# A change to a kernel

A Trainium2 kernel in raw Bass. Each change is traced through the code before it is run; then its result is given, and at the end why.

## The inputs

From the reference program:

~~~python
D_MODEL = 1024
BATCH = 1
SEQ = 256
DEPTH = 1
CONV_CH = 512
CONV_WIDTH = 31
N_HEADS = 8
HEAD_DIM = 64
ATTN_W = N_HEADS * HEAD_DIM
MOBA_BLOCK = 256
MOBA_TOPK = 3
Q_CHUNK = 128
N_EXPERTS = 32
TOP_K = 4
D_FF = D_MODEL
SWIGLU_LIMIT = 7.0
SWIGLU_ALPHA = 1.702
MOE_ROWS = 256
N_IN = 2 * CONV_CH + 3 * ATTN_W + 2 * D_MODEL
EPS = 1e-6
kernel_name = "hybrid_conformer_moba_moe_block"
_drawn_inputs = setup_inputs
def setup_inputs(seed: int = 0) -> dict:
    key = jax.random.key(seed)
    ks = jax.random.split(key, 20)
    L, D, C, A, E, F = DEPTH, D_MODEL, CONV_CH, ATTN_W, N_EXPERTS, D_FF
    n = jax.random.normal
    f32 = jnp.float32
    return {
        "x": n(ks[0], (BATCH, SEQ, D), f32),
        "norm1_g": 1.0 + 0.01 * n(ks[1], (L, D), f32),
        "w_in": n(ks[2], (L, D, N_IN), f32) * D ** -0.5,
        "b_gates": 0.01 * n(ks[3], (L, 2 * D), f32),
        "conv_dw": n(ks[4], (L, CONV_WIDTH, C), f32) * CONV_WIDTH ** -0.5,
        "conv_dw_b": 0.01 * n(ks[5], (L, C), f32),
        "conv_ln_g": 1.0 + 0.01 * n(ks[6], (L, C), f32),
        "conv_ln_b": 0.01 * n(ks[7], (L, C), f32),
        "w_conv_out": n(ks[8], (L, C, D), f32) * C ** -0.5,
        "q_norm_g": 1.0 + 0.01 * n(ks[9], (L, HEAD_DIM), f32),
        "k_norm_g": 1.0 + 0.01 * n(ks[10], (L, HEAD_DIM), f32),
        "w_attn_out": n(ks[11], (L, A, D), f32) * A ** -0.5,
        "w_out": n(ks[12], (L, D, D), f32) * D ** -0.5,
        "norm2_g": 1.0 + 0.01 * n(ks[13], (L, D), f32),
        "w_router": n(ks[14], (L, D, E), f32) * D ** -0.5,
        "b_router": 0.01 * n(ks[15], (L, E), f32),
        "w_up_gate": n(ks[16], (L, E, D, 2 * F), f32) * D ** -0.5,
        "b_up_gate": 0.01 * n(ks[17], (L, E, 2 * F), f32),
        "w_down": n(ks[18], (L, E, F, D), f32) * F ** -0.5,
        "b_down": 0.01 * n(ks[19], (L, E, D), f32),
    }
def setup_inputs(seed=0):
    import zlib
    import numpy as np
    out = dict(_drawn_inputs(seed))
    spreads = {}
    factors = {'norm1_g': 2.987,
     'b_gates': 8.0,
     'conv_dw_b': 8.72,
     'conv_ln_g': 68.217,
     'conv_ln_b': 76.35,
     'q_norm_g': 22.674,
     'k_norm_g': 8.0,
     'b_router': 10.332,
     'b_up_gate': 25.768,
     'b_down': 95.153,
     'norm2_g': 12.052}
    for name, (base, spread) in spreads.items():
        noise = np.random.default_rng([zlib.crc32(name.encode()), seed]).standard_normal(out[name].shape)
        drawn = base * np.exp(spread * noise) if base else spread * noise
        out[name] = __import__('jax').numpy.asarray(drawn.astype(out[name].dtype))
    for name, factor in factors.items():
        out[name] = (out[name] * factor).astype(out[name].dtype)
    return out
~~~

## The kernel

This version passes the check below. Parts that the changes do not touch are left out, as marked.

~~~python
import concourse.bass as bass
from concourse import mybir
from contextlib import ExitStack
F32 = mybir.dt.float32
F32R = mybir.dt.float32r
I32 = mybir.dt.int32
U32 = mybir.dt.uint32
ALU = mybir.AluOpType
ACT = mybir.ActivationFunctionType
AX = mybir.AxisListType
P = 128
T = 256
MT = T // P
D = 1024
KD = D // P
CC = 512
KC = CC // P
TAPS = 31
HEADS = 8
HD = 64
E = 32
TOPK = 4
FF = 1024
LIMIT = 7.0
ALPHA = 1.702
EPS = 1e-6
SLOTS = 32
REP = P // SLOTS
WIDE = 64
MAX_TILES = T // SLOTS
ITEMS = TOPK * T // SLOTS + E
T_FIRST, T_EXPERT, T_TILE, T_ORDER = 0, E + 1, E + 1 + ITEMS, E + 1 + 2 * ITEMS
TABLE = T_ORDER + E
WIDE_FIRST, WIDE_EVERY = 7, 4
GROUPS = 9
UPS = 4
DOWNS = 2
DOWNK = KD // DOWNS
UPK = KD // UPS
FAR = 1e30
def hybrid_block(nc, x, norm1_g, w_in, b_gates, conv_dw, conv_dw_b, conv_ln_g, conv_ln_b, w_conv_out,
# ... lines 42 to 44 left out
    with ctx:
        def sb(name, shape, dt=F32):
            return ctx.enter_context(nc.sbuf_tensor(name, shape, dt))
        def sem(name):
            return ctx.enter_context(nc.semaphore(name))
        def sb_placed(name, columns):
            t = sb(name, [P, columns])
            return t, nc.sbuf_base - 4 * columns
        UP_EVEN, EVEN_AT = sb_placed("up_even", KD * 2 * FF)
        UP_ODD, ODD_AT = sb_placed("up_odd", KD * 2 * FF)
        DOWN_EVEN, DOWN_AT = sb_placed("down_even", KD * D)
        DOWN_ODD, ODD_DOWN_AT = sb_placed("down_odd", KD * D)
        up = [r[:, :].rearrange("p (k n) -> p k n", k=KD) for r in (UP_EVEN, UP_ODD)]
        down = [r[:, :].rearrange("p (k n) -> p k n", k=KD) for r in (DOWN_EVEN, DOWN_ODD)]
        REG_U, REG_E = DOWN_ODD[:, 0:2048], DOWN_ODD[:, 4096:8192]
        E_AT = ODD_DOWN_AT + 4 * 4096
        REG_H = sb("reg_h", [P, 2048])
        REG_M = sb("reg_m", [P, 1280])
        REG_R = sb("reg_r", [P, 1152])
        slots = [REG_E, DOWN_EVEN[:, 0:4096], DOWN_EVEN[:, 4096:8192]]
        def part(name, at, column, n):
            return nc.alloc_sbuf_tensor_at(name, [P, n], F32R, offset=at + 4 * column)
# ... lines 67 to 74 left out
        def tmp(at, n, **kw):
            v = UP_ODD[:, at:at + n]
            return v.rearrange("p (a b) -> p a b", **kw) if kw else v
# ... lines 78 to 94 left out
        hx = REG_H[:, :].rearrange("p (m d) -> p m d", m=MT)
        uT = REG_U.rearrange("p (k t) -> p k t", k=KD)
        mixT = uT
        u2T = uT
        def features(m):
            return hx[:, m, :].rearrange("t (f k) -> t k f", k=KD)
        rows = REG_R[0:30, 512:640]
# ... lines 102 to 105 left out
        eqg = REG_R[:, 768:1024].rearrange("p (m j e) -> p m j e", m=MT, j=TOPK)
        trow = REG_R[0:1, 1088:1088 + ITEMS]
        past = REG_R[0:E, 1024:1024 + ITEMS]
        ACT_AC = REG_M[:, 0:512]
        ACT_A, ACT_C = ACT_AC[0:64, :], ACT_AC[64:P, :]
        YR = REG_M[:, 768:1280]
        actT = REG_R[:, 896:1152].rearrange("p (r s) -> p r s", r=4)
        XT = REG_R[:, 0:KD * SLOTS].rearrange("p (j c) -> p j c", j=2)
        XS = REG_R[:, KD * SLOTS:2 * KD * SLOTS]
        hot = REG_R[:, 512:512 + MT * SLOTS].rearrange("p (m s) -> p m s", m=MT)
        hotg = REG_R[:, 640:896].rearrange("p (m s) -> p m s", m=MT)
        outs = UP_EVEN[:, 0:2048].rearrange("p (m d) -> p m d", m=MT)
# ... lines 118 to 120 left out
        ident = sb("ident", [P, P])
# ... lines 122 to 126 left out
        g2c = sb("g2c", [P, KD])
# ... lines 128 to 149 left out
        before = REG_M[0:E, 562:562 + E]
# ... lines 151 to 158 left out
        gslot = sb("gslot", [P, 1])
        bup = sb("bup", [P, 512])
# ... lines 161 to 164 left out
        dwb, lng, lnb = par[:, 16:20], par[:, 20:24], par[:, 24:28]
        qg, kg = par[:, 28:29], par[:, 29:30]
        bank = [ctx.enter_context(nc.psum_tensor(f"bank{i}", [P, 512], F32)) for i in range(8)]
        UP, ACT_T, GA, YB = bank[0:4]
        ACT_B = UP[0:64, :]
        def up_columns(a, k, q):
            return up[a][:, k, 512 * q:512 * q + 512]
        S_BANKS, T_BANK, O_BANK = bank[4:6], bank[6], bank[7]
        PAR_BANK, RSTD_BANK = bank[4:6]
        acc = bank[4:8]
        def sems(names):
            return [sem(n) for n in names.split()]
        par_in, g1_in, small_in, bup_in, bdown_in, out_sem = sems("par_in g1_in small_in bup_in bdown_in out_sem")
# ... lines 178 to 181 left out
        down_in = [[sem(f"down_in{a}_{c}") for c in range(DOWNS)] for a in range(2)]
# ... lines 183 to 193 left out
        gates_ready, mix_ready = sems("gates_ready mix_ready")
        std2, rstd2, v0_ready, expg, tab_ready = sems("std2 rstd2 v0_ready expg tab_ready")
        gate_ready, wide_ready, cum_ready = sems("gate_ready wide_ready cum_ready")
        hot_built, rest_built, sel_ready, gathered, xs_ready = sems("hot_built rest_built sel_ready gathered xs_ready")
        xt_full, xt_ready, scattered, hotT_full, hotT_ready = sems("xt_full xt_ready scattered hotT_full hotT_ready")
        up_done = [sem(f"up_done{c}") for c in range(UPS)]
        down_done = [sem(f"down_done{c}") for c in range(DOWNS)]
        clip_ready, lin_ready, sigm_ready, act_ready, actT_full, actT_ready = sems(
            "clip_ready lin_ready sigm_ready act_ready actT_full actT_ready")
        y_high, y_ready, moe_step = sems("y_high y_ready moe_step")
        out_left, out_right = sems("out_left out_right")
        block = ctx.enter_context(nc.Block())
# ... lines 206 to 208 left out
        ATT_W, CONV_W, OUT_W = GROUPS, GROUPS + 1, GROUPS + 2
# ... lines 210 to 214 left out
        for half in range(2):
            stream.append((wout[:, :, 512 * half:512 * half + 512],
                           slots[(OUT_W + half) % 3].rearrange("p (k n) -> p k n", k=KD)))
        def w_parts(i):
            k = stream[i][1].shape[1]
            return [t[:, :].rearrange("p (k n) -> p k n", k=k) for t in (w_hi[i % 2], w_lo[i % 3])]
        def half_cols(w, b):
            n = w.shape[2] // 2
            return w[:, :, b * n:(b + 1) * n]
        def arrived(eng, i):
            eng.wait_ge(slot_in[i % 3], 16 * (i // 3 + (1 if i % 3 else 0)))
        U_XT = 0
        U_G = U_XT + 4
        def group_use(i, b):
            b += 2 * i
            return U_G + b + (b > 15) + (b > 16)
        U_MEAN, U_VAR = U_G + 16, U_G + 18
        U_ATT = U_G + 2 * GROUPS + 2
        U_CONV = U_ATT + 4
        U_OUT = U_CONV + 4
        U_U2T = U_OUT + 4
        U_LOG = U_U2T + 4
        U_TAB = U_LOG + 1
        U_WIDE = U_TAB + 2
        U_GT = U_TAB + 3
        U_KEYS = U_TAB + 4
        U_TURN = U_TAB + 6
        U_ENDS = U_TAB + 8
        U_ITEMS = U_TAB + 10
        SCORES = 2
        EXPS = SCORES + 1
        LAST_USE = [group_use(i, 1) for i in range(GROUPS)] + [U_ATT + 3, U_CONV + 3, U_OUT + 1, U_OUT + 3]
        def full(eng, u):
            eng.wait_ge(bank_full[u % 4], u // 4 + 1)
        def freed(eng, u):
            eng.wait_ge(bank_free[u % 4], u // 4 + 1)
        def used(eng, i):
            full(eng, LAST_USE[i])
        @block.sync
        def _(sp):
            for m in range(MT):
                sp.dma_start(hx[:, m, :], x[m * P:(m + 1) * P, :]).then_inc(x_in[m], 16)
            def up_part(a, c):
                n = UPK * 2 * FF
                return (UP_EVEN, UP_ODD)[a][:, n * c:n * c + n]
            def down_part(a, c, n):
                return (DOWN_EVEN, DOWN_ODD)[a][:, n * c:n * c + n]
            def load_up(a, c, e):
                n = UPK * 2 * FF
                sp.dma_start(up_part(a, c), w_up_gate[e, :, :].rearrange("(p k) n -> p (k n)", k=KD)[:, n * c:n * c + n]
                             ).then_inc(up_in[a][c], 16)
            def load_down(a, c, e):
                h, r = c // 2, c % 2 * 2 * D
                sp.dma_start(down_part(a, c, 2 * D), w_down[e, DOWNK * h * P:DOWNK * (h + 1) * P, :].rearrange("(p r) n -> p (r n)", r=DOWNK)[:, r:r + 2 * D]
                             ).then_inc(down_in[a][h], 16)
            for i, (src, dst) in enumerate(stream):
                if i >= 3:
                    used(sp, i - 3)
                if i == 0:
                    for c in range(4):
                        sp.dma_start(dst[:, 2 * c:2 * c + 2, :], src[:, 2 * c:2 * c + 2, :]).then_inc(g0_in[c], 16)
                    sp.dma_start(dwr, conv_dw).then_inc(par_in, 16)
                    sp.dma_start(rows[0:16, :], b_gates.rearrange("(r c) -> r c", c=P)).then_inc(par_in, 16)
                    for r, src in ((28, q_norm_g), (29, k_norm_g)):
                        sp.dma_start(rows[r:r + 1, :].rearrange("r (h d) -> r h d", h=2),
                                     src.rearrange("(r h d) -> r h d", r=1, h=1).to_broadcast([1, 2, HD])).then_inc(par_in, 16)
                else:
                    sp.dma_start(dst, src).then_inc(slot_in[i % 3], 16)
                if i == 5:
                    load_up(0, 3, 0)
                    for q in range(4):
                        sp.dma_start(bup[q * E:(q + 1) * E, :], b_up_gate[:, 512 * q:512 * q + 512]).then_inc(bup_in, 16)
                if i == CONV_W:
                    sp.wait_ge(pv_done, HEADS)
                    load_up(1, 3, 1)
# ... lines 290 to 310 left out
            def expert_of(t):
                return sp.value_load(cum[0:1, bass.ds(t + T_ORDER, 1)], min_val=0, max_val=E - 1)
            def items_before(t):
                return sp.value_load(cum[0:1, bass.ds(t + T_FIRST, 1)], min_val=1, max_val=ITEMS - 1)
            def fetch_up(a, e, items):
                n = UPK * 2 * FF
                for c in range(UPS):
                    sp.wait_ge(up_done[c], items)
                    sp.dma_start(up_part(a, c), w_up_gate[bass.ds(e, 1), :, :].rearrange("e (p k) n -> p (e k n)", k=KD)[:, n * c:n * c + n]
                                 ).then_inc(up_in[a][c], 16)
            def fetch_down(a, e, items):
                for c in range(DOWNS):
                    sp.wait_ge(down_done[c], items)
                    sp.dma_start(down_part(a, c, DOWNK * D), w_down[bass.ds(e, 1), DOWNK * c * P:DOWNK * (c + 1) * P, :].rearrange("e (p r) n -> p (e r n)", r=DOWNK)
                                 ).then_inc(down_in[a][c], 16)
            with sp.Fori(1, E // 2) as pair:
                for a in range(2):
# ... lines 328 to 331 left out
                    fetch_down(a, e, items)
            sp.wait_ge(up_done[UPS - 1], items_before(E - 1))
            sp.dma_start(bdown, b_down).then_inc(bdown_in, 16)
            for m in range(MT):
# ... lines 336 to 376 left out
        def _(act):
            steps = [0]
            def step(ins):
                steps[0] += 1
                ins.then_inc(act_step, 1)
                act.wait_ge(act_step, steps[0])
# ... lines 383 to 397 left out
            def weights_high(i, b):
                if i == 0:
                    for c in range(4):
                        act.wait_ge(g0_in[c], 16)
                else:
                    arrived(act, i)
                nc.scalar.activation(half_cols(w_parts(i)[0], b), half_cols(stream[i][1], b), ACT.Identity).then_inc(w_hi_ready, 1)
# ... lines 405 to 438 left out
            def gate_bank(b, func):
                u = group_use(5, b)
                full(act, u)
                for c in range(2):
                    k = 2 * b + c
                    ins = nc.scalar.activation(gates[:, k, :], bank[u % 4][:, c * T:(c + 1) * T], func, bias=bgc[:, k:k + 1])
                ins.then_inc(bank_free[u % 4], 1)
# ... lines 446 to 495 left out
            for b in range(4):
                act.wait_ge(mix_ready, b + 1)
                if b == 0:
                    full(act, LAST_USE[GROUPS - 1])
                nc.scalar.activation(u_r[0][:, 2 * b:2 * b + 2, :], mixT[:, 2 * b:2 * b + 2, :], ACT.Identity).then_inc(mix_hi, 1)
            full(act, U_CONV + 3)
            for b in range(2):
# ... lines 503 to 515 left out
                ins = nc.scalar.activation(gt4[:, m, :], top[:, m, 0:TOPK], ACT.Exp, bias=st[:, 16 + m:17 + m],
                                           accum_out=st[:, 18 + m:19 + m])
            ins.then_inc(expg, 1)
            def rows_copied(n, src):
                act.wait_ge(gathered, n + 1)
                nc.scalar.activation(XS, src, ACT.Identity).then_inc(xs_ready, 1)
            rows_copied(0, GA[:, 0:256])
            act.wait_ge(cum_ready, 1)
            items = act.value_load(cum[0:1, E:E + 1], min_val=1, max_val=ITEMS - 1)
            with act.Fori(0, items) as n:
                act.wait_ge(clip_ready, n + 1)
                nc.scalar.activation(ACT_B, ACT_A, ACT.Sigmoid, scale=ALPHA).then_inc(sigm_ready, 1)
                rows_copied(n + 1, YB[:, 0:256])
                act.wait_ge(actT_full, n + 1)
                nc.scalar.activation(actT, ACT_T[:].rearrange("p (r s) -> p r s", r=4)[:, :, 0:2 * SLOTS],
                                     ACT.Identity).then_inc(actT_ready, 1)
                act.wait_ge(down_done[DOWNS - 1], n + 1)
                act.wait_ge(scattered, n + 1)
                nc.scalar.activation(YR, YB[:], ACT.Identity, scale=gslot[:]).then_inc(y_high, 1)
                act.wait_ge(y_high, 2 * n + 1)
                for half in range(2):
                    r = slice(half * 64, half * 64 + 64)
                    ins = nc.scalar.activation(ys[0:64, half, :], YR[r, :], ACT.Identity)
                ins.then_inc(y_high, 1)
            act.wait_ge(scattered, items + 1)
            for m in range(MT):
                nc.scalar.activation(outs[:, m, 0:512], acc[2 * m][:], ACT.Identity).then_inc(out_left, 1)
        @block.vector
        def _(dve):
            steps = [0]
            def done(ins):
                steps[0] += 1
                ins.then_inc(dve_step, 1)
                return steps[0]
            def step(ins):
                dve.wait_ge(dve_step, done(ins))
            nc.vector.memset(ys[:].bitcast(F32), 0.0).then_inc(y_ready, 1)
            nc.vector.memset(hotT[:].bitcast(F32), 0.0).then_inc(hotT_ready, 1)
            dve.wait_ge(ssx, 1)
            nc.vector.reciprocal(st[:, 4:6], st[:, 2:4]).then_inc(rstd_ready, 1)
# ... lines 556 to 569 left out
            def weights_low(i, b):
                hi, lo = w_parts(i)
                dve.wait_ge(w_hi_ready, 2 * i + b)
                nc.vector.tensor_tensor(half_cols(lo, b), half_cols(stream[i][1], b), half_cols(hi, b).bitcast(F32),
                                        ALU.subtract).then_inc(w_lo_ready, 1)
# ... lines 575 to 631 left out
            def attention_low(c):
                dve.wait_ge(o_hi, c + 1)
                nc.vector.tensor_tensor(ao_r[1][:, c, :], O_BANK[:, 0:T], ao_r[0][:, c, :].bitcast(F32), ALU.subtract).then_inc(o_read, 1)
# ... lines 635 to 691 left out
            def mix_low(b):
                dve.wait_ge(mix_hi, b + 1)
                m = slice(2 * b, 2 * b + 2)
                nc.vector.tensor_tensor(u_r[1][:, m, :], mixT[:, m, :], u_r[0][:, m, :].bitcast(F32), ALU.subtract).then_inc(mix_lo, 1)
# ... lines 696 to 710 left out
            def add_to_h(n, m):
                u = U_OUT + 2 * n + m
                full(dve, u)
                hs = hx[:, m, n * 512:(n + 1) * 512]
                nc.vector.tensor_tensor(hs, hs, bank[u % 4][:], ALU.add).then_inc(bank_free[u % 4], 1)
# ... lines 716 to 729 left out
            def build_hot(slot, e):
                for m in range(MT):
                    nc.vector.tensor_scalar(hot[:, m, :], slot, pos[:, m, e], st[:, 6 + m:7 + m], ALU.is_equal, ALU.mult).then_inc(hot_built, 1)
            def build_rest(slot, e):
                for m in range(MT):
                    nc.vector.tensor_scalar(hotg[:, m, :].rearrange("p (r s) -> p r s", r=REP),
                                            slot.unsqueeze(1).to_broadcast([P, REP, SLOTS]),
                                            pos[:, m, e], None, ALU.is_equal).then_inc(rest_built, 1)
                    nc.vector.tensor_scalar(gcur[:, m:m + 1], gate[:, m, e], 1.0, None, ALU.mult).then_inc(rest_built, 1)
            def build_sel(e):
                nc.vector.tensor_scalar(sel[:], quarter_of[:], pick[:, e], None, ALU.mult).then_inc(sel_ready, 1)
# ... lines 741 to 768 left out
            dve.wait_ge(expert_const, 4)
            nc.vector.tensor_scalar(wide[:], cn, float(WIDE), later[:], ALU.is_gt, ALU.mult).then_inc(wide_ready, 1)
            dve.wait_ge(tab_ready, 1)
            step(nc.vector.scalar_tensor_tensor(pos[:], tb[:, 0:2 * E].rearrange("p (m e) -> p m e", m=MT), 1.0, msk[:],
# ... lines 773 to 776 left out
            slot_starts = iota[0:E, 0:T].rearrange("e (k s) -> e k s", s=SLOTS)[:, 1:MAX_TILES, 0]
            nc.vector.tensor_scalar(steps_over[:, 1:MAX_TILES], slot_starts, cn, None, ALU.is_lt).then_inc(bank_free[U_TAB % 4], 1)
            freed(dve, U_TAB)
            step(nc.vector.tensor_reduce(exp_col[:, 0:1], steps_over[:], AX.X, ALU.add))
# ... lines 781 to 785 left out
            nc.vector.tensor_tensor(key[:, 3:4], key[:, 2:3], key[:, 0:1], ALU.add).then_inc(bank_free[U_WIDE % 4], 1)
            nc.vector.tensor_reduce(gate[:], eqg.rearrange("p m j e -> p m e j"), AX.X, ALU.add).then_inc(gate_ready, 1)
            freed(dve, U_WIDE)
            def rows_to_xt(n):
                dve.wait_ge(xt_full, n + 1)
                nc.vector.tensor_tensor(XT.rearrange("p j (q s) -> p j q s", q=REP),
                                        GA[:, 256:512].rearrange("p (j q s) -> p j q s", j=2, q=REP),
                                        g2c.rearrange("p (q j) -> p j q", j=2).unsqueeze(3).to_broadcast([P, 2, REP, SLOTS]),
                                        ALU.mult).then_inc(xt_ready, 1)
            full(dve, U_KEYS)
            step(nc.vector.tensor_scalar(before[:], bank[U_KEYS % 4][0:E, 0:E], key[:, 3:4], None, ALU.is_lt))
            step(nc.vector.tensor_reduce(turn[:], before[:], AX.X, ALU.add))
            nc.vector.tensor_scalar(at_turn[:], iota[0:E, 0:E + 1], turn[:], None, ALU.is_equal).then_inc(bank_free[U_KEYS % 4], 1)
            full(dve, U_GT)
            nc.vector.tensor_copy(gT[:], bank[U_GT % 4][0:E, 0:T]).then_inc(bank_free[U_GT % 4], 1)
            rows_to_xt(0)
            full(dve, U_TURN)
            nc.vector.tensor_copy(by_turn[:], bank[U_TURN % 4][0:E, 0:2]).then_inc(bank_free[U_TURN % 4], 1)
            full(dve, U_ENDS)
            nc.vector.tensor_scalar(past, iota[0:E, 0:ITEMS], bank[U_ENDS % 4][0:E, 0:1], None, ALU.is_ge).then_inc(bank_free[U_ENDS % 4], 1)
            full(dve, U_ITEMS)
            ib = bank[U_ITEMS % 4]
# ... lines 808 to 810 left out
            step(nc.vector.tensor_tensor(trow, iota[0:1, 0:ITEMS], ib[0:1, 128:128 + ITEMS], ALU.subtract))
            nc.vector.tensor_scalar(cum[0:1, T_TILE:T_TILE + ITEMS], trow, MAX_TILES - 1.0, None, ALU.min).then_inc(cum_ready, 1)
            def expert_of(n):
                return dve.value_load(cum[0:1, bass.ds(n + T_EXPERT, 1)], min_val=0, max_val=E - 1)
            def slot_of(n):
                j = dve.value_load(cum[0:1, bass.ds(n + T_TILE, 1)], min_val=0, max_val=MAX_TILES - 1)
                return iota[:, bass.ds(j * SLOTS, SLOTS)]
            dve.wait_ge(cum_ready, 1)
            items = dve.value_load(cum[0:1, E:E + 1], min_val=1, max_val=ITEMS - 1)
            with dve.Fori(0, items) as n:
                build_rest(slot_of(n), bass.ds(expert_of(n), 1))
                following = expert_of(n + 1)
                build_hot(slot_of(n + 1), bass.ds(following, 1))
                dve.wait_ge(up_done[UPS - 1], n + 1)
                nc.vector.tensor_scalar(ACT_A, UP[0:64, :], LIMIT, None, ALU.min).then_inc(clip_ready, 1)
                nc.vector.tensor_scalar(ACT_C, UP[64:P, :], LIMIT, -LIMIT, ALU.min, ALU.max).then_inc(lin_ready, 1)
                dve.wait_ge(lin_ready, n + 1)
                dve.wait_ge(clip_ready, n + 1)
                nc.vector.scalar_tensor_tensor(ACT_C, ACT_C, 1.0, ACT_A, ALU.add, ALU.mult).then_inc(moe_step, 1)
                dve.wait_ge(moe_step, 2 * n + 1)
                dve.wait_ge(sigm_ready, n + 1)
                nc.vector.tensor_tensor(ACT_A, ACT_C, ACT_B, ALU.mult).then_inc(act_ready, 1)
                build_sel(bass.ds(following, 1))
                dve.wait_ge(hotT_full, n + 1)
                nc.vector.tensor_copy(hotT[:], GA[:, 0:T].rearrange("p (m t) -> p m t", m=MT)).then_inc(moe_step, 1)
                nc.vector.tensor_copy(gslot[:], GA[:, T:T + 1]).then_inc(hotT_ready, 1)
                rows_to_xt(n + 1)
                dve.wait_ge(y_high, 2 * n + 2)
                dve.wait_ge(y_ready, n + 1)
                for half in range(2):
                    r = slice(half * 64, half * 64 + 64)
                    ins = nc.vector.tensor_tensor(ys[64:P, half, :], YR[r, :], ys[0:64, half, :].bitcast(F32), ALU.subtract)
                ins.then_inc(y_ready, 1)
            dve.wait_ge(scattered, items + 1)
            for m in range(MT):
                nc.vector.tensor_copy(outs[:, m, 512:1024], acc[2 * m + 1][:]).then_inc(out_right, 1)
        @block.tensor
        def _(pe):
            mm = nc.tensor.matmul
            def claim(u):
                if u >= 4:
                    freed(pe, u - 4)
            def product(o, lhs, rhs, n):
                for k in range(n):
                    ins = mm(o, lhs(k), rhs(k), start=(k == 0), stop=(k == n - 1))
                return ins
# ... lines 857 to 869 left out
            def product3(o, lhs, rhs, n, before=None):
                for k in range(n):
                    if before:
                        before(k)
                    for i, (a, b) in enumerate(((0, 0), (0, 1), (1, 0))):
                        ins = mm(o, lhs(a, k), rhs(b, k), start=(k == 0 and i == 0), stop=(k == n - 1 and i == 2))
                return ins
            def split(i, b):
                pe.wait_ge(w_lo_ready, 2 * i + b)
# ... lines 879 to 909 left out
            def token_group(i, base, before=None):
                w = w_parts(i)
                for b in range(2):
                    split(i, b)
                    for m in range(MT):
                        u = base + m
                        if b == 0:
                            claim(u)
                        ins = product3(bank[u % 4][:, b * T:(b + 1) * T], lambda a, k: u_r[a][:, k, m * P:(m + 1) * P],
                                       lambda a, k: w[a][:, k, b * T:(b + 1) * T], KD, before if b == 0 and m == 0 else None)
                        if b == 1:
                            ins.then_inc(bank_full[u % 4], 1)
            for i in range(2, 5):
                token_group(i, U_G + 2 * i)
            def head(h):
                q0 = (h % 2) * HD
                return slice(q0, q0 + HD), h // 2
            def scores(h):
                r, c = head(h)
                if h < 2:
                    pe.wait_ge(qkT_ready, 4)
                else:
                    pe.wait_ge(s_read, h - 1)
                s = S_BANKS[h % 2]
                mm(s[:, 0:P], qT[r, c, 0:P], kT[r, c, 0:P], start=True, stop=True)
                mm(s[:, P:3 * P], qT[r, c, P:T], kT[r, c, :], start=True, stop=True).then_inc(s_full, 1)
            def transposed_probs(h):
                pe.wait_ge(p_scaled, 2 * h + 2)
                if h >= 1:
                    pe.wait_ge(t_read, h)
                for j in range(3):
                    ins = nc.tensor.transpose(T_BANK[:, j * P:(j + 1) * P], sc[h % 3][:, j * P:(j + 1) * P], ident[:])
                ins.then_inc(t_full, 1)
            def attend(h):
                r, c = head(h)
                pe.wait_ge(t_read, h + 1)
                if h % 2 == 0 and h >= 2:
                    pe.wait_ge(o_read, h // 2)
                p = pT[h % 2]
                v = [vv[:, m, h * HD:(h + 1) * HD] for m in range(MT)]
                mm(O_BANK[r, 0:P], v[0], p[:, 0, :], start=True, stop=True)
                mm(O_BANK[r, P:T], v[0], p[:, 1, :], start=True, stop=False)
                mm(O_BANK[r, P:T], v[1], p[:, 2, :], start=False, stop=True).then_inc(pv_done, 1)
            def qk_transposes():
                pe.wait_ge(qk_scaled, 2)
                for j in range(4):
                    i, m = divmod(j, 2)
                    for c in range(KC):
                        ins = nc.tensor.transpose(bank[4 + j][:, c * P:(c + 1) * P], (qn, kn)[i][:, m, c * P:(c + 1) * P], ident[:])
                    ins.then_inc(qkT_full, 1)
# ... lines 960 to 984 left out
            def branch(i, base, src, b):
                if b % 2 == 0:
                    split(i, b // 2)
                w = w_parts(i)
                u = base + b
                claim(u)
                for c in range(2):
                    ch = 2 * b + c
                    ins = product3(bank[u % 4][:, c * T:(c + 1) * T], lambda a, k: w[a][:, k, ch * P:(ch + 1) * P],
                                   lambda a, k: src[a][:, k, :], KC)
                ins.then_inc(bank_full[u % 4], 1)
# ... lines 996 to 1002 left out
            def transpose_h(m):
                freed(pe, U_OUT + m)
                freed(pe, U_OUT + 2 + m)
                for b in range(2):
                    u = U_U2T + 2 * m + b
                    claim(u)
                    for j in range(4):
                        k = 4 * b + j
                        ins = nc.tensor.transpose(bank[u % 4][:, j * P:(j + 1) * P], features(m)[:, k, :], ident[:])
                    ins.then_inc(bank_full[u % 4], 1)
            def logits(m):
                for b in range(2):
                    freed(pe, U_U2T + 2 * m + b)
                return product(bank[U_LOG % 4][:, m * E:(m + 1) * E], lambda k: u2T[:, k, m * P:(m + 1) * P], lambda k: wr[:, k, :], KD)
# ... lines 1017 to 1033 left out
            def seed(j):
                return mm(acc[j][:], ident[:], hx[:, j // 2, j % 2 * 512:(j % 2 + 1) * 512], start=True, stop=False, skip_group_check=True)
# ... lines 1036 to 1040 left out
            def gather(o):
                for m in range(MT):
                    for q in range(REP):
                        ins = mm(o[q * SLOTS:(q + 1) * SLOTS, 0:256].rearrange("s (k f) -> s k f", k=2), hot[:, m, :], features(m)[:, 2 * q:2 * q + 2, :],
                                 start=(m == 0), stop=(m == MT - 1))
                ins.then_inc(gathered, 1)
            def rows_transposed():
                for j in range(2):
                    ins = nc.tensor.transpose(GA[:, 256 + j * P:256 + (j + 1) * P], XS[:, j * P:(j + 1) * P], ident[:])
                ins.then_inc(xt_full, 1)
            pe.wait_ge(tab_ready, 1)
            claim(U_TAB)
            tb = bank[U_TAB % 4]
# ... lines 1054 to 1060 left out
            mm(bank[U_WIDE % 4][0:E, 0:1], tri[0:E, 0:E], wide[:], start=True, stop=True).then_inc(bank_full[U_WIDE % 4], 1)
            pe.wait_ge(hot_built, MT)
            gather(GA)
            freed(pe, U_WIDE)
            claim(U_KEYS)
            mm(bank[U_KEYS % 4][0:E, 0:E], key[:, 3:4].to_broadcast([E, E]), ident[0:E, 0:E], start=True, stop=True).then_inc(bank_full[U_KEYS % 4], 1)
            pe.wait_ge(gate_ready, 1)
            claim(U_GT)
            for m in range(MT):
                ins = mm(bank[U_GT % 4][0:E, m * P:(m + 1) * P], gate[:, m, :], ident[:], start=True, stop=True)
            ins.then_inc(bank_full[U_GT % 4], 1)
            pe.wait_ge(xs_ready, 1)
            rows_transposed()
            freed(pe, U_KEYS)
            claim(U_TURN)
            o = bank[U_TURN % 4]
# ... lines 1077 to 1079 left out
            def bias(n):
                pe.wait_ge(sel_ready, n + 1)
                mm(UP[:], sel[:], bup[:], start=True, stop=False, skip_group_check=True)
            freed(pe, U_GT)
            pe.wait_ge(bup_in, 64)
            bias(0)
            freed(pe, U_TURN)
            claim(U_ENDS)
            tiles, jump = by_turn[:, 0:1], by_turn[:, 1:2]
            mm(bank[U_ENDS % 4][0:E, 0:1], tri[0:E, 0:E], tiles, start=True, stop=False)
            mm(bank[U_ENDS % 4][0:E, 0:1], ident[0:E, 0:E], tiles, start=False, stop=True).then_inc(bank_full[U_ENDS % 4], 1)
            claim(U_ITEMS)
            ib = bank[U_ITEMS % 4]
# ... lines 1093 to 1097 left out
            def scatter():
                for m in range(MT):
                    for half in range(2):
                        ins = mm(acc[2 * m + half][:], hotT[:, m, :], ys[:, half, :], start=False, stop=False, skip_group_check=True)
                ins.then_inc(scattered, 1)
            def tile(n, a, pair):
                pe.wait_ge(xt_ready, n + 1)
                for k in range(KD):
                    if k % UPK == 0:
                        pe.wait_ge(up_in[a][k // UPK], 16 * pair + 16)
                    for q in range(REP):
                        ins = mm(UP[q * SLOTS:(q + 1) * SLOTS, :], XT[:, k % 2, k // 2 * SLOTS:(k // 2 + 1) * SLOTS], up_columns(a, k, q),
                                 start=False, stop=(k == KD - 1), skip_group_check=True)
                    if k % UPK == UPK - 1:
                        ins.then_inc(up_done[k // UPK], 1)
                pe.wait_ge(y_ready, n + 1)
                pe.wait_ge(hotT_ready, n + 1)
                scatter()
                pe.wait_ge(rest_built, 2 * MT * n + 2 * MT)
                for m in range(MT):
                    nc.tensor.transpose(GA[:, m * P:(m + 1) * P], hotg[:, m, :], ident[:])
                mm(GA[:, T:T + 1], hotg[:, 0, :], gcur[:, 0:1], start=True, stop=False)
                mm(GA[:, T:T + 1], hotg[:, 1, :], gcur[:, 1:2], start=False, stop=True).then_inc(hotT_full, 1)
                pe.wait_ge(hot_built, MT * n + 2 * MT)
                gather(YB)
                pe.wait_ge(act_ready, n + 1)
                for r in range(4):
                    ins = nc.tensor.transpose(ACT_T[:, r * P:(r + 1) * P], ACT_AC.rearrange("p (f r) -> p r f", r=4)[:, r, :], ident[:])
                ins.then_inc(actT_full, 1)
                bias(n + 1)
                pe.wait_ge(xs_ready, n + 2)
                pe.wait_ge(hotT_ready, n + 2)
                rows_transposed()
                pe.wait_ge(actT_ready, n + 1)
                for c in range(DOWNS):
                    pe.wait_ge(down_in[a][c], 16 * pair + 32)
                    for r in range(DOWNK):
                        for half in range(2):
                            row = (2 * half + r % 2) * SLOTS
                            ins = mm(YB[row:row + SLOTS, :], actT[:, r, c * SLOTS:(c + 1) * SLOTS],
                                     down[a][:, DOWNK * c + r, half * 512:(half + 1) * 512], start=(c == 0 and r < 2),
                                     stop=(c == DOWNS - 1 and r >= DOWNK - 2), skip_group_check=True)
                    ins.then_inc(down_done[c], 1)
            def tiles_of(e, a, pair):
                first = pe.value_load(cum[0:1, bass.ds(e, 1)], min_val=0, max_val=ITEMS - 1)
                end = pe.value_load(cum[0:1, bass.ds(e + 1, 1)], min_val=1, max_val=ITEMS - 1)
                with pe.Fori(first, end) as n:
                    tile(n, a, pair)
# ... lines 1146 to 1160 left out
            pe.wait_ge(y_ready, items + 1)
            pe.wait_ge(hotT_ready, items + 1)
            scatter()
_INS = ["x", "norm1_g", "w_in", "b_gates", "conv_dw", "conv_dw_b", "conv_ln_g", "conv_ln_b", "w_conv_out",
        "q_norm_g", "k_norm_g", "w_attn_out", "w_out", "norm2_g", "w_router", "b_router",
        "w_up_gate", "b_up_gate", "w_down", "b_down"]
def kernel(**inputs):
# ... lines 1168 to 1172 left out
    for name in _INS:
# ... lines 1174 to 1176 left out
        args.append(nc.dram_tensor("in_" + name, a.shape, mybir.dt.from_np(a.dtype), kind="ExternalInput").ap())
    result = nc.dram_tensor("out_0", (T, D), F32, kind="ExternalOutput").ap()
# ... lines 1179 to 1182 left out
~~~

## The check

Each version is built for the chip and then run in the instruction-level simulator with its race detector on. The run must end, and the outputs must be finite and agree with the reference within bounds. A version can fail by a data race, a semaphore race, a deadlock, NaN or inf, wrong values, a read of memory that it has not written, or a refusal by the build. The simulator fills memory that was never written with NaN and refuses most reads of bytes that still belong to an earlier tile.

## Change 1, to the kernel above

~~~diff
--- before.py
+++ after.py
@@ -106,12 +106,10 @@
         eqg = REG_R[:, 768:1024].rearrange("p (m j e) -> p m j e", m=MT, j=TOPK)
         trow = REG_R[0:1, 1088:1088 + ITEMS]
         past = REG_R[0:E, 1024:1024 + ITEMS]
-        ACT_AC = REG_M[:, 0:512]
-        ACT_A, ACT_C = ACT_AC[0:64, :], ACT_AC[64:P, :]
+        ACT_A, ACT_B, ACT_C = [REG_M[:, 256 * i:256 * i + 256] for i in range(3)]
         YR = REG_M[:, 768:1280]
-        actT = REG_R[:, 896:1152].rearrange("p (r s) -> p r s", r=4)
-        XT = REG_R[:, 0:KD * SLOTS].rearrange("p (j c) -> p j c", j=2)
-        XS = REG_R[:, KD * SLOTS:2 * KD * SLOTS]
+        actT = REG_R[:, 896:1152].rearrange("p (r s) -> p r s", r=KD)
+        XT = REG_R[:, 0:KD * SLOTS].rearrange("p (k s) -> p k s", k=KD)
         hot = REG_R[:, 512:512 + MT * SLOTS].rearrange("p (m s) -> p m s", m=MT)
         hotg = REG_R[:, 640:896].rearrange("p (m s) -> p m s", m=MT)
         outs = UP_EVEN[:, 0:2048].rearrange("p (m d) -> p m d", m=MT)
@@ -165,10 +163,9 @@
         dwb, lng, lnb = par[:, 16:20], par[:, 20:24], par[:, 24:28]
         qg, kg = par[:, 28:29], par[:, 29:30]
         bank = [ctx.enter_context(nc.psum_tensor(f"bank{i}", [P, 512], F32)) for i in range(8)]
-        UP, ACT_T, GA, YB = bank[0:4]
-        ACT_B = UP[0:64, :]
+        UP, ROWS, GA, YB = bank[0:4]
         def up_columns(a, k, q):
-            return up[a][:, k, 512 * q:512 * q + 512]
+            return up[a][:, k, :].rearrange("p (g f) -> p g f", g=2)[:, :, 256 * q:256 * q + 256]
         S_BANKS, T_BANK, O_BANK = bank[4:6], bank[6], bank[7]
         PAR_BANK, RSTD_BANK = bank[4:6]
         acc = bank[4:8]
@@ -194,12 +191,11 @@
         gates_ready, mix_ready = sems("gates_ready mix_ready")
         std2, rstd2, v0_ready, expg, tab_ready = sems("std2 rstd2 v0_ready expg tab_ready")
         gate_ready, wide_ready, cum_ready = sems("gate_ready wide_ready cum_ready")
-        hot_built, rest_built, sel_ready, gathered, xs_ready = sems("hot_built rest_built sel_ready gathered xs_ready")
-        xt_full, xt_ready, scattered, hotT_full, hotT_ready = sems("xt_full xt_ready scattered hotT_full hotT_ready")
+        hot_built, rest_built, sel_ready, gathered, rows_turned = sems("hot_built rest_built sel_ready gathered rows_turned")
+        xt_ready, scattered, hotT_full, hotT_ready = sems("xt_ready scattered hotT_full hotT_ready")
         up_done = [sem(f"up_done{c}") for c in range(UPS)]
         down_done = [sem(f"down_done{c}") for c in range(DOWNS)]
-        clip_ready, lin_ready, sigm_ready, act_ready, actT_full, actT_ready = sems(
-            "clip_ready lin_ready sigm_ready act_ready actT_full actT_ready")
+        clip_ready, lin_ready, sigm_ready, act_ready, actT_ready = sems("clip_ready lin_ready sigm_ready act_ready actT_ready")
         y_high, y_ready, moe_step = sems("y_high y_ready moe_step")
         out_left, out_right = sems("out_left out_right")
         block = ctx.enter_context(nc.Block())
@@ -264,9 +260,9 @@
                 sp.dma_start(up_part(a, c), w_up_gate[e, :, :].rearrange("(p k) n -> p (k n)", k=KD)[:, n * c:n * c + n]
                              ).then_inc(up_in[a][c], 16)
             def load_down(a, c, e):
-                h, r = c // 2, c % 2 * 2 * D
-                sp.dma_start(down_part(a, c, 2 * D), w_down[e, DOWNK * h * P:DOWNK * (h + 1) * P, :].rearrange("(p r) n -> p (r n)", r=DOWNK)[:, r:r + 2 * D]
-                             ).then_inc(down_in[a][h], 16)
+                n = 2 * D
+                sp.dma_start(down_part(a, c, n), w_down[e, :, :].rearrange("(p r) n -> p (r n)", r=KD)[:, n * c:n * c + n]
+                             ).then_inc(down_in[a][c // 2], 16)
             for i, (src, dst) in enumerate(stream):
                 if i >= 3:
                     used(sp, i - 3)
@@ -283,7 +279,8 @@
                 if i == 5:
                     load_up(0, 3, 0)
                     for q in range(4):
-                        sp.dma_start(bup[q * E:(q + 1) * E, :], b_up_gate[:, 512 * q:512 * q + 512]).then_inc(bup_in, 16)
+                        sp.dma_start(bup[q * E:(q + 1) * E, :].rearrange("e (g f) -> e g f", g=2),
+                                     b_up_gate.rearrange("e (g h f) -> e g h f", g=2, h=4)[:, :, q, :]).then_inc(bup_in, 16)
                 if i == CONV_W:
                     sp.wait_ge(pv_done, HEADS)
                     load_up(1, 3, 1)
@@ -319,9 +316,10 @@
                     sp.dma_start(up_part(a, c), w_up_gate[bass.ds(e, 1), :, :].rearrange("e (p k) n -> p (e k n)", k=KD)[:, n * c:n * c + n]
                                  ).then_inc(up_in[a][c], 16)
             def fetch_down(a, e, items):
+                n = DOWNK * D
                 for c in range(DOWNS):
                     sp.wait_ge(down_done[c], items)
-                    sp.dma_start(down_part(a, c, DOWNK * D), w_down[bass.ds(e, 1), DOWNK * c * P:DOWNK * (c + 1) * P, :].rearrange("e (p r) n -> p (e r n)", r=DOWNK)
+                    sp.dma_start(down_part(a, c, n), w_down[bass.ds(e, 1), :, :].rearrange("e (p r) n -> p (e r n)", r=KD)[:, n * c:n * c + n]
                                  ).then_inc(down_in[a][c], 16)
             with sp.Fori(1, E // 2) as pair:
                 for a in range(2):
@@ -516,20 +514,13 @@
                 ins = nc.scalar.activation(gt4[:, m, :], top[:, m, 0:TOPK], ACT.Exp, bias=st[:, 16 + m:17 + m],
                                            accum_out=st[:, 18 + m:19 + m])
             ins.then_inc(expg, 1)
-            def rows_copied(n, src):
-                act.wait_ge(gathered, n + 1)
-                nc.scalar.activation(XS, src, ACT.Identity).then_inc(xs_ready, 1)
-            rows_copied(0, GA[:, 0:256])
             act.wait_ge(cum_ready, 1)
             items = act.value_load(cum[0:1, E:E + 1], min_val=1, max_val=ITEMS - 1)
             with act.Fori(0, items) as n:
                 act.wait_ge(clip_ready, n + 1)
                 nc.scalar.activation(ACT_B, ACT_A, ACT.Sigmoid, scale=ALPHA).then_inc(sigm_ready, 1)
-                rows_copied(n + 1, YB[:, 0:256])
-                act.wait_ge(actT_full, n + 1)
-                nc.scalar.activation(actT, ACT_T[:].rearrange("p (r s) -> p r s", r=4)[:, :, 0:2 * SLOTS],
-                                     ACT.Identity).then_inc(actT_ready, 1)
                 act.wait_ge(down_done[DOWNS - 1], n + 1)
+                act.wait_ge(hotT_ready, n + 2)
                 act.wait_ge(scattered, n + 1)
                 nc.scalar.activation(YR, YB[:], ACT.Identity, scale=gslot[:]).then_inc(y_high, 1)
                 act.wait_ge(y_high, 2 * n + 1)
@@ -786,19 +777,18 @@
             nc.vector.tensor_tensor(key[:, 3:4], key[:, 2:3], key[:, 0:1], ALU.add).then_inc(bank_free[U_WIDE % 4], 1)
             nc.vector.tensor_reduce(gate[:], eqg.rearrange("p m j e -> p m e j"), AX.X, ALU.add).then_inc(gate_ready, 1)
             freed(dve, U_WIDE)
-            def rows_to_xt(n):
-                dve.wait_ge(xt_full, n + 1)
-                nc.vector.tensor_tensor(XT.rearrange("p j (q s) -> p j q s", q=REP),
-                                        GA[:, 256:512].rearrange("p (j q s) -> p j q s", j=2, q=REP),
-                                        g2c.rearrange("p (q j) -> p j q", j=2).unsqueeze(3).to_broadcast([P, 2, REP, SLOTS]),
-                                        ALU.mult).then_inc(xt_ready, 1)
+            def rows_to_xt(n, rows):
+                dve.wait_ge(gathered, n + 1)
+                nc.vector.transpose(XT, rows[:, 0:256].rearrange("p (f k) -> p k f", k=KD)).then_inc(rows_turned, 1)
+                dve.wait_ge(rows_turned, n + 1)
+                nc.vector.tensor_tensor(XT, XT, g2c[:].unsqueeze(2).to_broadcast([P, KD, SLOTS]), ALU.mult).then_inc(xt_ready, 1)
             full(dve, U_KEYS)
             step(nc.vector.tensor_scalar(before[:], bank[U_KEYS % 4][0:E, 0:E], key[:, 3:4], None, ALU.is_lt))
             step(nc.vector.tensor_reduce(turn[:], before[:], AX.X, ALU.add))
             nc.vector.tensor_scalar(at_turn[:], iota[0:E, 0:E + 1], turn[:], None, ALU.is_equal).then_inc(bank_free[U_KEYS % 4], 1)
             full(dve, U_GT)
             nc.vector.tensor_copy(gT[:], bank[U_GT % 4][0:E, 0:T]).then_inc(bank_free[U_GT % 4], 1)
-            rows_to_xt(0)
+            rows_to_xt(0, GA)
             full(dve, U_TURN)
             nc.vector.tensor_copy(by_turn[:], bank[U_TURN % 4][0:E, 0:2]).then_inc(bank_free[U_TURN % 4], 1)
             full(dve, U_ENDS)
@@ -821,20 +811,23 @@
                 build_rest(slot_of(n), bass.ds(expert_of(n), 1))
                 following = expert_of(n + 1)
                 build_hot(slot_of(n + 1), bass.ds(following, 1))
+                dve.wait_ge(up_done[0], n + 1)
+                build_sel(bass.ds(following, 1))
                 dve.wait_ge(up_done[UPS - 1], n + 1)
-                nc.vector.tensor_scalar(ACT_A, UP[0:64, :], LIMIT, None, ALU.min).then_inc(clip_ready, 1)
-                nc.vector.tensor_scalar(ACT_C, UP[64:P, :], LIMIT, -LIMIT, ALU.min, ALU.max).then_inc(lin_ready, 1)
+                nc.vector.tensor_scalar(ACT_A, UP[:, 0:256], LIMIT, None, ALU.min).then_inc(clip_ready, 1)
+                nc.vector.tensor_scalar(ACT_C, UP[:, 256:512], LIMIT, -LIMIT, ALU.min, ALU.max).then_inc(lin_ready, 1)
                 dve.wait_ge(lin_ready, n + 1)
                 dve.wait_ge(clip_ready, n + 1)
                 nc.vector.scalar_tensor_tensor(ACT_C, ACT_C, 1.0, ACT_A, ALU.add, ALU.mult).then_inc(moe_step, 1)
                 dve.wait_ge(moe_step, 2 * n + 1)
                 dve.wait_ge(sigm_ready, n + 1)
                 nc.vector.tensor_tensor(ACT_A, ACT_C, ACT_B, ALU.mult).then_inc(act_ready, 1)
-                build_sel(bass.ds(following, 1))
+                dve.wait_ge(act_ready, n + 1)
+                nc.vector.transpose(actT, ACT_A.rearrange("p (f r) -> p r f", r=KD)).then_inc(actT_ready, 1)
                 dve.wait_ge(hotT_full, n + 1)
                 nc.vector.tensor_copy(hotT[:], GA[:, 0:T].rearrange("p (m t) -> p m t", m=MT)).then_inc(moe_step, 1)
                 nc.vector.tensor_copy(gslot[:], GA[:, T:T + 1]).then_inc(hotT_ready, 1)
-                rows_to_xt(n + 1)
+                rows_to_xt(n + 1, ROWS)
                 dve.wait_ge(y_high, 2 * n + 2)
                 dve.wait_ge(y_ready, n + 1)
                 for half in range(2):
@@ -1041,13 +1034,9 @@
             def gather(o):
                 for m in range(MT):
                     for q in range(REP):
-                        ins = mm(o[q * SLOTS:(q + 1) * SLOTS, 0:256].rearrange("s (k f) -> s k f", k=2), hot[:, m, :], features(m)[:, 2 * q:2 * q + 2, :],
+                        ins = mm(o[q * SLOTS:(q + 1) * SLOTS, 0:256], hot[:, m, :], hx[:, m, 256 * q:256 * q + 256],
                                  start=(m == 0), stop=(m == MT - 1))
                 ins.then_inc(gathered, 1)
-            def rows_transposed():
-                for j in range(2):
-                    ins = nc.tensor.transpose(GA[:, 256 + j * P:256 + (j + 1) * P], XS[:, j * P:(j + 1) * P], ident[:])
-                ins.then_inc(xt_full, 1)
             pe.wait_ge(tab_ready, 1)
             claim(U_TAB)
             tb = bank[U_TAB % 4]
@@ -1069,8 +1058,6 @@
             for m in range(MT):
                 ins = mm(bank[U_GT % 4][0:E, m * P:(m + 1) * P], gate[:, m, :], ident[:], start=True, stop=True)
             ins.then_inc(bank_full[U_GT % 4], 1)
-            pe.wait_ge(xs_ready, 1)
-            rows_transposed()
             freed(pe, U_KEYS)
             claim(U_TURN)
             o = bank[U_TURN % 4]
@@ -1106,7 +1093,7 @@
                     if k % UPK == 0:
                         pe.wait_ge(up_in[a][k // UPK], 16 * pair + 16)
                     for q in range(REP):
-                        ins = mm(UP[q * SLOTS:(q + 1) * SLOTS, :], XT[:, k % 2, k // 2 * SLOTS:(k // 2 + 1) * SLOTS], up_columns(a, k, q),
+                        ins = mm(UP[q * SLOTS:(q + 1) * SLOTS, :], XT[:, k, :], up_columns(a, k, q),
                                  start=False, stop=(k == KD - 1), skip_group_check=True)
                     if k % UPK == UPK - 1:
                         ins.then_inc(up_done[k // UPK], 1)
@@ -1119,24 +1106,18 @@
                 mm(GA[:, T:T + 1], hotg[:, 0, :], gcur[:, 0:1], start=True, stop=False)
                 mm(GA[:, T:T + 1], hotg[:, 1, :], gcur[:, 1:2], start=False, stop=True).then_inc(hotT_full, 1)
                 pe.wait_ge(hot_built, MT * n + 2 * MT)
-                gather(YB)
-                pe.wait_ge(act_ready, n + 1)
-                for r in range(4):
-                    ins = nc.tensor.transpose(ACT_T[:, r * P:(r + 1) * P], ACT_AC.rearrange("p (f r) -> p r f", r=4)[:, r, :], ident[:])
-                ins.then_inc(actT_full, 1)
+                gather(ROWS)
+                pe.wait_ge(clip_ready, n + 1)
+                pe.wait_ge(lin_ready, n + 1)
                 bias(n + 1)
-                pe.wait_ge(xs_ready, n + 2)
-                pe.wait_ge(hotT_ready, n + 2)
-                rows_transposed()
                 pe.wait_ge(actT_ready, n + 1)
                 for c in range(DOWNS):
                     pe.wait_ge(down_in[a][c], 16 * pair + 32)
-                    for r in range(DOWNK):
+                    for r in range(DOWNK * c, DOWNK * (c + 1)):
                         for half in range(2):
                             row = (2 * half + r % 2) * SLOTS
-                            ins = mm(YB[row:row + SLOTS, :], actT[:, r, c * SLOTS:(c + 1) * SLOTS],
-                                     down[a][:, DOWNK * c + r, half * 512:(half + 1) * 512], start=(c == 0 and r < 2),
-                                     stop=(c == DOWNS - 1 and r >= DOWNK - 2), skip_group_check=True)
+                            ins = mm(YB[row:row + SLOTS, :], actT[:, r, :], down[a][:, r, half * 512:(half + 1) * 512],
+                                     start=(r < 2), stop=(r >= KD - 2), skip_group_check=True)
                     ins.then_inc(down_done[c], 1)
             def tiles_of(e, a, pair):
                 first = pe.value_load(cum[0:1, bass.ds(e, 1)], min_val=0, max_val=ITEMS - 1)
~~~

### Trace

1. The hunks, in order.
 - Views: `ACT_A`, `ACT_B`, `ACT_C` become `REG_M` columns 0:256, 256:512 and 512:768 on 128 partitions. `actT` and `XT` become [P, 8, 32]. `XS` goes.
 - Banks: bank 1 is renamed `ROWS`. `ACT_B` leaves bank 0. `up_columns` returns [P, 2, 256].
 - Semaphores: `xs_ready`, `xt_full` and `actT_full` go; `rows_turned` arrives.
 - SP: new orders for `load_down`, `bup` and `fetch_down`.
 - ACT: row copies and the `actT` copy go; a wait on `hotT_ready` n+2 arrives.
 - DVE: `rows_to_xt` becomes a transpose and a multiply. `build_sel` moves earlier. Clips cover 128 partitions, and a transpose into `actT` is added.
 - PE: `gather` moves plain `hx` slices, `rows_transposed` and the four `ACT_T` transposes go, `bias(n + 1)` waits on the clips, and the down loop is renumbered.

2. Feature order of XT. `gather` puts `hx[:, m, 256 * q:256 * q + 256]` at partitions 32q+s, so column j is feature 256q+j. The VectorE transpose works on 32×32 blocks, as the Trainium skill's "VectorE: DVE Perf Modes" states. Its input view is column 8f+k. Thus `XT[32q+f, k, s]` holds feature 256q+8f+k = 8(32q+f)+k = 8p+k. The up weights are loaded "(p k) n", row 8p+k. The old multiply used `g2c` at k = 2q+j for that same feature, so `g2c[p, k]` agrees. Example: p=33, k=5 comes from q=1, f=1, column 13, feature 269 = 8·33+5.

3. Up columns and bias. For q=3 the moving operand is gate columns 768:1024 followed by 1792:2048, so `UP` 0:256 is gate and 256:512 is linear. `bup` row 3·32+e gets `[:, :, 3, :]` of (g h f), the same columns. `sel` routes quarter q of `bup` to output partitions 32q+s as before. All 128 partitions and 512 columns are covered by the `start=True` matmul, so later `start=False` matmuls accumulate on set bits.

4. Down order. `actT[32q+f, r, s] = ACT_A[32q+s, 8f+r]`, feature 8p+r. `load_down` c=0..3 takes columns 2048c of "(p r) n" with r=8, rows r=2c and 2c+1, signalling `down_in[a][c//2]` twice: 32, matching `16 * pair + 32` at pair 0. `fetch_down` takes 4096c, r=4c..4c+3, adding 16 per pair. PE reads r 0..3 after chunk 0 and 4..7 after chunk 1. Starts: r=0 opens rows 0 and 64, r=1 opens rows 32 and 96; each quadrant is opened once. Stops fall at r=6,7. The two parity sums per half land where `YR[r, :]` with r=0:64 or 64:128 expects them.

5. Are the new operands legal? The transposes have one tensor input, fp32. PSUM is readable by VectorE, and the outputs are in SBUF. Input and output both have shape [P, 8, 32]. The up matmul has a 2-D output of 512 elements and a moving view of 2·256 = 512, one bank, the counts matching. Whether the builder also compares dimension lists cannot be read here; the old `gather` did reshape its output, which leaves some doubt. ROWS matmuls have 256 columns on both sides.

6. Prologue of the rows. `gather(GA)` raises `gathered` to 1. DVE `rows_to_xt(0, GA)` waits 1, transposes, waits `rows_turned` 1, multiplies, and `xt_ready` becomes 1. PE meanwhile uses units 44, 45, 47, 49, 51, banks 0, 1, 3, 1, 3, so no PE write meets the DVE read in bank 2. Tile 0 writes GA only after `xt_ready` 1. No cycle arises, since `gather(GA)` is issued before anything needing DVE's later work.

7. XT and ROWS in the loop. In trip n, DVE overwrites XT after `gathered` n+2 and after `up_done[3]` n+1, so the readers of tile n are done. n=0: gathered 2; n=5: gathered 7, rows_turned 7, xt_ready 7. PE tile n+1 waits `xt_ready` n+2 before anything and so before its `gather(ROWS)` rewrites bank 1. First use of bank 1: unit 49 is read by DVE ahead of `cum_ready`, and PE waits `hot_built` 4, which comes from inside the loop. `hot` is rewritten in trip n+1, after the DVE passed `gathered` n+2. The multiply reads XT in place with equal patterns, behind its wait; the same-engine read-after-write needs that semaphore per the VectorE page, and it is there.

8. Does moving `build_sel` overwrite `sel` under `bias(n)`? It waits `up_done[0]` n+1. That matmul follows `bias(n)` on PE, and matmuls complete in program order per the Trainium skill's "TensorE: Matmul & The Clock Gate". `sel_ready` becomes n+2, which `bias(n + 1)` awaits. Ordered.

9. Bank 0. `bias(n + 1)` clears and rewrites UP. Its readers are the two clips, awaited through `clip_ready` and `lin_ready` n+1. Sigmoid now reads and writes SBUF only. The PE no longer waits `act_ready`, and nothing else in bank 0 needs it.

10. Activation buffers. Clip A, clip C, wait both, product into C, wait `moe_step` 2n+1 and `sigm_ready`, product into A, wait `act_ready` n+1, transpose. Sigmoid has finished reading ACT_A before it is overwritten. ACT rewrites ACT_B only after `clip_ready` n+2, past the DVE wait on `act_ready` n+1. `moe_step` rises twice per trip: 1, 2, then 3, 4, as awaited. `actT` for trip n+1 is rewritten after DVE passed `y_high` 2n+2, which ACT raises after `down_done[1]` n+1, so PE's reads are complete; that chain also passes the previous transpose's read of ACT_A.

11. `gslot`. Formerly ACT was held through the row path; now `hotT_ready` n+2 is explicit: memset gives 1, trip 0 gives 2. Its rewrite in trip n+1 follows `y_high` 2n+2. YB: down matmuls of tile n+1 come after `y_ready` n+2, behind ACT's read. GA: tile n+1 waits `hotT_ready` n+2, issued after both DVE copies on a strict FIFO queue.

12. Deadlock check, trip n. PE issues up, scatter, `hotT_full`, gather, then waits clips, sel and `actT_ready`. DVE needs `up_done`, `sigm_ready`, then `hotT_full` and `gathered`, none of which depends on PE's blocking points; its later wait on `y_high` 2n+2, which does, comes after it has raised `actT_ready`. ACT needs `clip_ready`, `down_done`, `hotT_ready`, `scattered`. Every wait points backwards. Last trip: the extra gather, bias and XT are produced but simply unused, with initialised tables as before.

13. Overlays. ACT_C newly covers `before` at 562:594; its last reader is DVE's awaited reduction in the prologue. Other names on lines 151 to 158 are left out, so whether any loop-lived one sits at `REG_M` 512:768 is not visible. `XT` 0:256 and `actT` 896:1152 keep their old bytes; `past` and `trow` are consumed before `cum_ready`.

14. Weighing. Layouts agree on 8p+k and 8p+r, counts line up, and each removed wait has a replacement. The riskiest new access is the DVE transpose of `ROWS` into XT, closed by `dve.wait_ge(gathered, n + 1)` and, for the readers, `up_done[UPS - 1]`. Residual doubt is a builder shape refusal or a hidden overlay in `REG_M`. The forecast is a pass.

Verdict before the run: it passes the check (chance of passing: 86 in 100).

### Result

The version passed the check.

## Why change 1 passed

A near version failed with a data race:

~~~text
RaceCondition: Single-core race (core 0)
READ(gslot) without proper synchronization with prior op WRITE(gslot) which is DVE instruction #305, but this READ is only synchronized with DVE instructions through #303.
Prior Instruction I-1374 : DVE TensorCopy out=[dt.float32@gslot_set:[[1, 128], [1, 1]]] in=[dt.float32@bank2_set+256:[[512, 128], [1, 1]]]  update:S[hotT_ready]++1
Current Instruction I-625 : ACT Activation wait:S[scattered]>=R[Activation_tmp_619] out=[dt.float32@reg_m_set+768:[[1280, 128], [1, 512]]] in=[dt.float32@bank3_set:[[512, 128], [1, 512]], 0, dt.float32@gslot_set:[[1, 128], [1, 1]], 0] func=ActivationFunctionType.Identity  update:S[y_high]++1
~~~

From that version to this one:

~~~diff
--- before.py
+++ after.py
@@ -521,4 +521,5 @@
                 nc.scalar.activation(ACT_B, ACT_A, ACT.Sigmoid, scale=ALPHA).then_inc(sigm_ready, 1)
                 act.wait_ge(down_done[DOWNS - 1], n + 1)
+                act.wait_ge(hotT_ready, n + 2)
                 act.wait_ge(scattered, n + 1)
                 nc.scalar.activation(YR, YB[:], ACT.Identity, scale=gslot[:]).then_inc(y_high, 1)
~~~

The easiest place to break was ACT's read of `gslot` in `nc.scalar.activation(YR, YB[:], ACT.Identity, scale=gslot[:])`. In the kernel before the change, PE waited `pe.wait_ge(hotT_ready, n + 2)` ahead of `rows_transposed()` and the down matmuls, so ACT's wait on `down_done` carried the order from DVE's copy. The change removes that PE wait. The latest DVE signal of trip n that the down matmuls then wait for is `actT_ready` n+1, which the DVE transpose raises before the `hotT` and `gslot` copies. The added `act.wait_ge(hotT_ready, n + 2)` restores the order directly: the memset gives 1 and trip n gives n+2.

The near version lacks exactly that line. Its message names I-1374, the DVE copy from `bank2_set+256` into `gslot` with `update:S[hotT_ready]`, as instruction #305, and the ACT read I-625 as synchronized only through #303. Likely #303 is the transpose into `actT`, with the `hotT` copy between, which fits the printed order of the three. The `scattered` wait does not help, since the scatter is issued before `hotT_full`. The rule, that a read on another engine needs a wait covering the write, comes from the message and from the Bass synchronization rules. The code supplies the covering increment.

On a chip. No chip run of this version is shown, and a pass in the simulator leaves that open.

The trace in hindsight. The forecast was right. Step 11 decided it: "now `hotT_ready` n+2 is explicit". It closed the very read that the near version's message names, though step 14 ranked the `ROWS` transpose as riskier. Recounted: units 44, 45, 47, 49, 51 fall in banks 0, 1, 3, 1, 3; p=33, k=5 gives feature 269; `before` spans 562:594. The run settles step 5's doubt about operand shapes in the builder and step 13's doubt about a hidden overlay in `REG_M` 512:768, which rested on left-out lines.

To carry over. When a change deletes a stage whose wait on one engine also ordered another engine's read through a later semaphore, list every operand of that read, scalar operands such as `scale=gslot[:]` included, and find the wait that now covers each one's last write.
